# A change to a kernel

A Trainium2 kernel in Tile. Each change is traced through the code before it is run; then its result is given, and at the end why.

## The inputs

From the reference program:

~~~python
D_MODEL = 1024
BATCH = 1
SEQ = 256
DEPTH = 2
HEAD_DIM = 64
A_HEADS = 4
A_KEY_DIM = 64
A_VAL_DIM = 64
A_CHUNK = 16
B_CHANNELS = 256
B_KERNEL = 31
C_HEADS = 4
C_PATTERNS = ((128, 1), (512, 4), (2048, 16))
C_BLOCK = 64
D_HEADS = 4
D_KV_HEADS = 2
D_HALF_WINDOW = 128
ROPE_THETA = 500000.0
ROPE_DIM = HEAD_DIM // 4
FFN_DIM = 2816
N_EXPERTS = 8
TOP_K = 2
EXPERT_DIM = 3584
MOE_BLOCK = 128
A_WIDTH = A_HEADS * A_VAL_DIM
B_WIDTH = B_CHANNELS
C_WIDTH = C_HEADS * HEAD_DIM
D_WIDTH = D_HEADS * HEAD_DIM
MIX_WIDTH = A_WIDTH + B_WIDTH + C_WIDTH + D_WIDTH
IN_SIZES = (A_HEADS * A_KEY_DIM, A_HEADS * A_KEY_DIM, A_HEADS * A_KEY_DIM, A_WIDTH, A_WIDTH,
            B_CHANNELS, B_CHANNELS,
            C_WIDTH, C_WIDTH, C_WIDTH,
            D_WIDTH, D_KV_HEADS * HEAD_DIM, D_KV_HEADS * HEAD_DIM)
IN_WIDTH = sum(IN_SIZES)
DEEPNORM_ALPHA = (2 * DEPTH) ** 0.25
DEEPNORM_BETA = (8 * DEPTH) ** -0.25
LN_EPS = 1e-5
RMS_EPS = 1e-6
NEG_INF = -1e30
def setup_inputs(seed: int = 0) -> dict:
    key = jax.random.key(seed)
    ks = jax.random.split(key, 24)
    nrm = lambda k, shape, scale: jax.random.normal(k, shape, jnp.float32) * scale
    n_dense = (DEPTH + 1) // 2
    n_moe = DEPTH // 2
    return {
        "x": nrm(ks[0], (BATCH, SEQ, D_MODEL), 1.0),
        "c": nrm(ks[1], (BATCH, D_MODEL), 1.0),
        "positions": jnp.broadcast_to(jnp.arange(SEQ, dtype=jnp.int32), (BATCH, SEQ)),
        "w_ada": nrm(ks[2], (DEPTH, D_MODEL, 6 * D_MODEL), 0.1 * D_MODEL ** -0.5),
        "b_ada": nrm(ks[3], (DEPTH, 6 * D_MODEL), 0.01),
        "w_in": nrm(ks[4], (DEPTH, D_MODEL, IN_WIDTH), D_MODEL ** -0.5),
        "w_out": nrm(ks[5], (DEPTH, MIX_WIDTH, D_MODEL), DEEPNORM_BETA * MIX_WIDTH ** -0.5),
        "a_lower_bound": nrm(ks[6], (DEPTH, A_HEADS * A_KEY_DIM), 0.5),
        "a_norm_w": 1.0 + nrm(ks[7], (DEPTH, A_VAL_DIM), 0.02),
        "b_conv_w": nrm(ks[8], (DEPTH, B_KERNEL, B_CHANNELS), B_KERNEL ** -0.5),
        "b_conv_b": nrm(ks[9], (DEPTH, B_CHANNELS), 0.02),
        "b_norm_w": 1.0 + nrm(ks[10], (DEPTH, B_CHANNELS), 0.02),
        "b_norm_b": nrm(ks[11], (DEPTH, B_CHANNELS), 0.02),
        "d_sink": nrm(ks[12], (DEPTH, D_HEADS), 1.0),
        "ln_w": 1.0 + nrm(ks[13], (DEPTH, 2, D_MODEL), 0.02),
        "ln_b": nrm(ks[14], (DEPTH, 2, D_MODEL), 0.02),
        "ffn_w_up": nrm(ks[15], (n_dense, D_MODEL, 2 * FFN_DIM), D_MODEL ** -0.5),
        "ffn_w_down": nrm(ks[16], (n_dense, FFN_DIM, D_MODEL), DEEPNORM_BETA * FFN_DIM ** -0.5),
        "moe_router": nrm(ks[17], (n_moe, D_MODEL, N_EXPERTS), D_MODEL ** -0.5),
        "moe_w_up": nrm(ks[18], (n_moe, N_EXPERTS, D_MODEL, 2 * EXPERT_DIM), D_MODEL ** -0.5),
        "moe_w_down": nrm(ks[19], (n_moe, N_EXPERTS, EXPERT_DIM, D_MODEL), DEEPNORM_BETA * EXPERT_DIM ** -0.5),
    }
def setup_inputs(seed=0):
    import zlib
    import numpy as np
    out = dict(_drawn_inputs(seed))
    spreads = {}
    factors = {'b_ada': 3.317,
     'a_lower_bound': 4.691,
     'a_norm_w': 23.037,
     'b_conv_b': 4.759,
     'b_norm_w': 23.973,
     'b_norm_b': 8.0,
     'd_sink': 70.593}
    for name, (base, spread) in spreads.items():
        noise = np.random.default_rng([zlib.crc32(name.encode()), seed]).standard_normal(out[name].shape)
        drawn = base * np.exp(spread * noise) if base else spread * noise
        out[name] = __import__('jax').numpy.asarray(drawn.astype(out[name].dtype))
    for name, factor in factors.items():
        out[name] = (out[name] * factor).astype(out[name].dtype)
    return out
~~~

## The kernel

This version passes the check below. Parts that the changes do not touch are left out, as marked.

~~~python
import math
from contextlib import ExitStack
import numpy as np
import concourse.bass as bass
from concourse import mybir
F32 = mybir.dt.float32
F32R = mybir.dt.float32r
I32 = mybir.dt.int32
U32 = mybir.dt.uint32
U8 = mybir.dt.uint8
AF = mybir.ActivationFunctionType
ALU = mybir.AluOpType
AX = mybir.AxisListType
P = 128
S = 256
NB = S // P
D = 1024
KD = D // P
# ... lines 19 to 21 left out
CONV = 31
# ... lines 23 to 27 left out
NE = 8
EDIM = 3584
FB = 256
NFB = FFN // FB
NEB = EDIM // FB
# ... lines 33 to 36 left out
RING = 10
RAW = 4
KS = ((4, 5, 0, 1, 6, 7, 2, 3), (4, 5, 2, 3, 0, 1, 6, 7))
TAIL = 4
AHEAD = 1
HOLD = 3
PAIRS = 6
# ... lines 44 to 52 left out
MANY = (0, 1, 2)
FEW = (3, 4, 5, 6, 7)
ROWS = (P, P + QD, P, HD, QD, QD, QD, QD)
OVER = 1
LEAD = 4
LAST = 5
# ... lines 59 to 69 left out
        same = (s // (2 * h)) == (u // (2 * h))
# ... lines 71 to 90 left out
def lay_out(i):
# ... lines 92 to 99 left out
    aq, aff, afb, ai, ag, bv, bg, cq, ck, cv = [cols[256 * j:256 * j + 256] for j in range(10)]
# ... lines 101 to 103 left out
    order = np.concatenate([z, aq, ai, cq, ck, dq, dk, dv, cv, ag, bv, bg])
# ... lines 105 to 116 left out
    def up(w, nb):
        lead = w.shape[:-2]
        w = w.reshape(*lead, 2, 4, P, 2, nb, FB)
        k = len(lead)
        return w.transpose(*range(k), k + 4, k, k + 2, k + 1, k + 3, k + 5)
# ... lines 122 to 128 left out
OUTS = {"out": ((S, D), F32)}
def trunk(tc, a, dbg=None):
    nc = tc.nc
    ctx = ExitStack()
    V, A, T, G = nc.vector, nc.scalar, nc.tensor, nc.gpsimd
    const = ctx.enter_context(tc.tile_pool(name="const", bufs=1))
    base = ctx.enter_context(tc.tile_pool(name="base", bufs=1))
    sml = ctx.enter_context(tc.tile_pool(name="sml", bufs=2))
    psm = ctx.enter_context(tc.tile_pool(name="psm", bufs=1, space=bass.MemoryType.PSUM))
    psa = ctx.enter_context(tc.tile_pool(name="psa", bufs=2, space=bass.MemoryType.PSUM))
    def show(name, ap):
        if dbg is not None and name in dbg:
            nc.gpsimd.dma_start(a[name], ap)
    def bank(tag):
        return psm.tile([P, 512], F32, name=tag, bufs=count[tag])
    def acc2():
        return [psa.tile([P, 512], F32, name=f"acc{j}") for j in range(2)]
    mix = ExitStack()
    work = mix.enter_context(tc.tile_pool(name="mix", bufs=1))
    count = {"pa": 2, "pb": 1, "pc": 1, "wp": 4, "hT": 4, "qS": 2, "FL": 2, "qk": 2, "qT": 2, "att": 2, "attT": 2,
             "aff": 2}
    def s4(name, tag, dt=F32):
        return work.tile([P, 1024], dt, name=name, tag=tag, bufs=count.get(tag, 1))
    def s2(name, tag):
        return work.tile([P, 512], F32, name=name, tag=tag, bufs=count.get(tag, 1))
    def s1(name, dt=F32):
        return base.tile([P, 256], dt, name=name, tag="k1", bufs=8)
    lo_, hi_ = slice(0, HD), slice(HD, P)
    sc = work.tile([P, D], F32, name="sc")
    nc.scalar.dma_start(sc, a["c"].to_broadcast([P, D]))
# ... lines 159 to 161 left out
    slots, inv = small[:, 3 * P:4 * P], small[:, 4 * P:4 * P + HR]
    slots2, slots4 = small[:, PACKED:PACKED + P], small[:, PACKED + P:PACKED + 2 * P]
    turns, prior, limits = [small[:, PLACES + NE * j:PLACES + NE * j + NE] for j in range(3)]
    bac = const.tile([P, DEPTH, 6, KD], F32, name="bac")
    nc.scalar.dma_start(bac, a["b_ada_c"])
    x = const.tile([P, NB, D], F32, name="x")
    nc.scalar.dma_start(x, a["x"].rearrange("(b p) d -> p b d", p=P))
    lnc = const.tile([P, DEPTH, 2, 2, KD], F32, name="lnc")
    lbr = work.tile([P, DEPTH, NH], F32, name="lbr")
    mraw = s4("mraw", "FL")[:, 0:(len(LEVELS) + 1) * P].rearrange("p (m t) -> p m t", t=P)
    conv = work.tile([P, DEPTH, 2, CONV + 3], F32, name="conv")
    anw = work.tile([P, DEPTH, HD], F32, name="anw")
    pos = work.tile([P, NB], I32, name="pos")
    bias = work.tile([P, 2, NB, S], F32, name="bias")
    sink = const.tile([P, DEPTH * NH], F32, name="sink")
    rtr = const.tile([P, KD, NE], F32, name="rtr")
# ... lines 178 to 184 left out
    def raw(name):
        return base.tile([P, 2048], F32, name=name, tag="raw", bufs=RAW)
    def split_w(src, name):
        return halves(load_w(src, name), name)
    def load_w(src, name):
        w = raw(name)
# ... lines 191 to 209 stand in the diff
        T.matmul(ps, xl, wh, start=False, stop=last)
    def split(h, lo, src):
        A.copy(h, src)
        return V.tensor_sub(lo, src, h.bitcast(F32))
    def rsqrt(v, eps, n):
        tile_ = lambda nm: s1(nm) if n == S else sml.tile([P, n], F32, name=nm, tag=f"{nm}{n}")
        ve, y, q = tile_("rs_v"), tile_("rs_y"), tile_("rs_q")
        V.tensor_scalar(ve, v, eps, None, op0=ALU.add)
        V.tensor_scalar(y.bitcast(U32), ve.bitcast(U32), 1, None, op0=ALU.logical_shift_right)
        V.tensor_scalar(y.bitcast(I32), y.bitcast(I32), -1.0, float(0x5F3759DF), op0=ALU.mult, op1=ALU.add)
# ... lines 220 to 227 left out
        for _ in range(3):
            V.tensor_mul(q, y, y)
            V.tensor_mul(q, q, ve)
            V.tensor_scalar(q, q, -0.5, 1.5, op0=ALU.mult, op1=ALU.add)
# ... lines 232 to 235 left out
    def affine(name, ps, q, cw, cb, n=P, act=False, into=None):
        t = s2(name, "aff") if into is None else into
        for j in range(4):
            k = 4 * q + j
            sl = slice(j * n, (j + 1) * n)
            if j % 2 or act:
                A.activation(t[:, sl], ps[:, sl], AF.Identity, scale=cw[:, k:k + 1], bias=cb[:, k:k + 1])
            else:
                V.tensor_scalar(t[:, sl], ps[:, sl], cw[:, k:k + 1], cb[:, k:k + 1], op0=ALU.mult, op1=ALU.add)
        return t
    def transposed(src, b, q):
        ps = bank("pa")
# ... lines 248 to 251 left out
    def to_T(src, b, q, hT, cw, cb, act=False):
        t = affine("hTf", transposed(src, b, q), q, cw, cb, act=act)
        h, lo = [u[:, :, b * P:(b + 1) * P] for u in hT[q]]
        return split(h, lo, t.rearrange("p (j t) -> p j t", j=4))
    A.activation(sc, sc, AF.Silu)
    mods = {}
    def ada_steps(todo):
        for l, piece, k in todo:
            if k == 0:
                mods[l, piece] = const.tile([P, KD], F32, name=f"mod{l}{piece}")
# ... lines 262 to 264 left out
            for i in range(2):
                wi = w[:, D * i:D * i + D]
                V.tensor_tensor_reduce(wi, wi, sc, 1.0, 0.0, ALU.mult, ALU.add, c[:, i:i + 1])
            V.scalar_tensor_tensor(c, c, float(piece in (1, 2, 4, 5)), bac[:, l, piece, k:k + 2], op0=ALU.add, op1=ALU.add)
            yield
    ada = ada_steps([(0, p, k) for k in range(0, KD, 2) for p in (1, 0)]
                    + [(*lp, k) for lp in ((0, 2), (0, 4), (0, 3), (0, 5), (1, 1), (1, 0), (1, 2), (1, 4), (1, 3), (1, 5))
                       for k in range(0, KD, 2)])
    def feed(n):
        for _ in range(n):
            next(ada, None)
    def gate_rows(l, piece, c):
        last = (l, piece) == (DEPTH - 1, 5)
        r = (base if last else work).tile([P, D], F32, name=f"gate{l}{piece}", tag="glast" if last else "gate", bufs=1)
        for h in range(2):
            diag = s2("gdiag", "aff")
            V.tensor_mul(diag.rearrange("p (k t) -> p k t", k=4), ident[:, None, :].to_broadcast([P, 4, P]),
                         c[:, 4 * h:4 * h + 4, None].to_broadcast([P, 4, P]))
            ps = bank("pc")
            T.matmul(ps, ones, diag, start=True, stop=True)
            A.copy(r[:, 512 * h:512 * h + 512], ps)
        return r
    def ln_cols(l, j, sc1, sh):
        cw, cb = [const.tile([P, KD], F32, name=f"{n}{l}{j}") for n in ("cw", "cb")]
# ... lines 289 to 292 left out
    def residual(b, y, g1):
        t = s4("ln_t", "qk")
        st = sml.tile([P, 2, 6], F32, name="bn_st")
        for q in range(2):
            n = slice(512 * q, 512 * q + 512)
            V.tensor_mul(t[:, n], y[q], g1[:, n])
            V.scalar_tensor_tensor(x[:, b, n], x[:, b, n], ALPHA, t[:, n], op0=ALU.mult, op1=ALU.add)
# ... lines 300 to 302 left out
        return mv, rsqrt(mv[:, 1:2], LN_EPS, 1)
    def normalise(b, mv, r):
        xh = s4("ln_xh", "qT")
        return xh, V.tensor_scalar(xh, x[:, b], mv[:, 0:1], r, op0=ALU.subtract, op1=ALU.mult)
    def norm_affine(l, j, xn, scale=1.0):
        for q in range(2):
            n = slice(512 * q, 512 * q + 512)
            wb = []
            for r in range(2):
                t = base.tile([P, 512], F32, name="lnr", tag="lnr", bufs=2)
                nc.gpsimd.dma_start(t, a["ln"][l, j, r:r + 1, n].to_broadcast([P, 512]))
                if scale != 1.0:
                    G.tensor_scalar(t, t, scale, None, op0=ALU.mult)
                wb.append(t)
            for b in range(NB):
                G.tensor_mul(x[:, b, n], xn[b][:, n], wb[0])
                G.tensor_add(x[:, b, n], x[:, b, n], wb[1])
    cos = work.tile([P, NB, HR], F32, name="cos")
    sin = work.tile([P, NB, HR], F32, name="sin")
    def rotary_tables():
# ... lines 323 to 335 left out
        for c in (c1, c2, c3):
            V.scalar_tensor_tensor(an, n_f, -c, an, op0=ALU.mult, op1=ALU.add)
        lim = 3.1415925
        V.tensor_scalar(an, an, lim, -lim, op0=ALU.min, op1=ALU.max)
        A.activation(sin, an, AF.Sin)
        A.activation(an, an, AF.Abs)
        V.tensor_scalar(an, an, -1.0, math.pi / 2, op0=ALU.mult, op1=ALU.add)
        A.activation(cos, an, AF.Sin)
    lbt = const.tile([P, NH], F32, name="lbt")
    direction = const.tile([P, 2], F32, name="direction")
    for j, rows in enumerate((lo_, hi_)):
# ... lines 347 to 349 left out
    def lower_bounds():
# ... lines 351 to 355 left out
        A.activation(e, e, AF.Exp)
# ... lines 357 to 362 left out
        V.tensor_scalar(omlb, lbt, -1.0, 1.0, op0=ALU.mult, op1=ALU.add)
    masks = work.tile([P, len(LEVELS) + 1, P], U8, name="masks")
    cu = work.tile([P, S + 2 * PAD], F32, name="cu")
    cup = work.tile([P, 2, S + 2 * PAD], F32R, name="cup")
    for e in (0, PAD + S):
        V.memset(cu[:, e:e + PAD], 0.0)
        for i in range(2):
            A.activation(cup[:, i, e:e + PAD], ident[:, 0:PAD], AF.Copy, scale=0.0)
    def mixer(l, hT, meanwhile):
        def weights(chunk):
            for q in range(2):
                w = early if (l, chunk, q) == (0, 0, 0) else load_w(a["w_in"][l, chunk, q], "win")
                for j, w in enumerate(halves(w, "win")):
                    for i in range(2):
                        yield 4 * q + 2 * j + i, [t[:, 512 * i:512 * i + 512] for t in w]
            feed(PROJ[l])
        def tokens(chunk, out):
            ac = acc2()
# ... lines 381 to 387 left out
        def channels(chunk):
            ac = [acc2() for _ in range(2)]
# ... lines 390 to 441 left out
        for what in ORDER[l]:
# ... lines 443 to 452 left out
        for what in "abc":
# ... lines 454 to 456 left out
    def project_out(l, yT):
# ... lines 458 to 461 left out
        def step(k, b, w, hs=range(2)):
            wh, wl = w
# ... lines 464 to 467 left out
        ws = {}
# ... lines 469 to 479 left out
    def group_a_gates(l, pz):
        F, U = s4("gF", "FL"), s4("gU", "U")
# ... lines 482 to 518 left out
        ps = [products(b, U, W) for b in range(NB)]
# ... lines 520 to 566 left out
    def group_b(l, yh, yl):
        y = s2("cy", "cy").rearrange("p (j t) -> p j t", j=2)
        wj = lambda t: conv[:, l, 0, t:t + 1]
        wp = work.tile([P, 2, CONV], F32R, name="conv_w")
        split(wp[:, 0], wp[:, 1], conv[:, l, 1, 0:CONV])
        ps = bank("pc")[:, 0:S]
# ... lines 573 to 586 left out
        ps = bank("pa").rearrange("p (b n) -> p b n", b=NB)
# ... lines 588 to 598 left out
        ps = bank("pa").rearrange("p (j t) -> p j t", j=2)
# ... lines 600 to 605 left out
    def group_cd(l, qk, vc, put):
# ... lines 607 to 630 left out
        for h in range(NH):
            heads.append((0, h // 2, 2 + h // 2, (lo_, hi_)[h % 2], lambda sb, h=h: vc[:, sb, h * HD:(h + 1) * HD]))
        for h in range(NH):
            kv = h // 2
            heads.append((1, h % 2, 2, (lo_, hi_)[kv],
                          lambda sb, kv=kv: qk[1][:, sb, 384 + kv * HD:384 + (kv + 1) * HD]))
        for g in range(2):
            y = s2("ycd", "ycd").rearrange("p (b n) -> p b n", b=NB)
            for b in range(NB):
                ls = sml.tile([P, NH], F32, name="ls")
                pairs = (((0, 2), (1, 3)), ((0, 1), (2, 3)))[g]
                ac = acc2()
                pT = []
                for i, pair in enumerate(pairs):
                    hs = slice(pair[0], pair[1] + 1, pair[1] - pair[0])
                    ps = ac[i].rearrange("p (h t) -> p h t", h=2)
                    for j, h in enumerate(pair):
                        ti, qc, kc, rows, _ = heads[4 * g + h]
                        T.matmul(ps[:, j], qv[ti][rows, qc, b * P:(b + 1) * P], qv[ti][rows, kc, :], start=True, stop=True)
                    s = s2("att", "att").rearrange("p (h t) -> p h t", h=2)
                    mx, nm = [sml.tile([P, 2], F32, name=n) for n in ("mx", "nm")]
                    for j in range(2):
                        V.tensor_tensor_reduce(s[:, j], ps[:, j], bias[:, g, b], 0.125, -3e38, ALU.add, ALU.max, mx[:, j:j + 1])
# ... lines 654 to 657 left out
                    for j, h in enumerate(pair):
                        A.activation(s[:, j], s[:, j], AF.Exp, bias=nm[:, j:j + 1], accum_out=ls[:, h:h + 1])
                    if g == 1:
                        es = sml.tile([P, 2], F32, name="es")
                        V.tensor_add(es, sk, nm)
                        A.activation(es, es, AF.Exp)
                        V.tensor_add(ls[:, hs], ls[:, hs], es)
                    pt = bank("pb")
# ... lines 666 to 668 left out
                    pT.append(s2("attT", "attT"))
                    A.copy(pT[i], pt)
                    yield
                po = bank("pb")
                for i, pair in enumerate(pairs):
                    for j, h in enumerate(pair):
# ... lines 675 to 682 left out
    def glu_up(ws, *rows):
        ps = [bank("pa") for _ in rows]
        for i, w in enumerate(ws):
            for k in (2 * i, 2 * i + 1):
                wh, wl = [t[:, 512 * (k % 2):512 * (k % 2) + 512] for t in w]
                for p, x_ in zip(ps, rows):
                    mm3(p, *x_(k), wh, wl, k == 0, k == KD - 1)
        return [glu_finish(glu_gate(p)) for p in ps]
    def glu_gate(p):
        g = s1("g_act")
# ... lines 693 to 705 stand in the diff
            T.transpose(ps2[:, j * P:(j + 1) * P], g[:, j * P:(j + 1) * P], ident)
        gh, gl = [s1(n, F32R).rearrange("p (j t) -> p j t", j=2) for n in ("g_h", "g_l")]
        split(gh, gl, ps2[:, 0:FB].rearrange("p (j t) -> p j t", j=2))
        return gh, gl
    def glu_down(ac, g, wd, first, last):
        gh, gl = g
        for h in range(2):
            n = slice(512 * h, 512 * h + 512)
            for j in range(2):
                wh, wl = wd[j]
                mm3(ac[h], gh[:, j], gl[:, j], wh[:, n], wl[:, n], first and j == 0, last and j == 1)
    def up_weights(src):
        for q in range(2):
            yield from split_w(src[q], "wup")
    def ffn(hT):
        accs = [acc2() for _ in range(NB)]
        rows = [lambda k, tb=slice(b * P, (b + 1) * P): [t[:, k % 4, tb] for t in hT[k // 4]] for b in range(NB)]
        def downs(f, gs):
            wd = split_w(a["f_dn"][f], "fdn")
            for b in range(NB):
                glu_down(accs[b], gs[b], wd, f == 0, f == NFB - 1)
        prev = None
        for f in range(NFB):
            gs = glu_up(up_weights(a["f_up"][f]), *rows)
            if prev is not None:
                downs(f - 1, prev)
            prev = gs
            feed(FEED[f])
            if f == 5:
# ... lines 735 to 746 stand in the diff
        many, few = blocks_of(*MANY), blocks_of(*FEW)
        rest, end = many[LEAD:], (len(few) - LAST) / len(few)
# ... lines 749 to 759 stand in the diff
        nc.sync.dma_start(ring[n % RING], a["m_up"][e, f, i] if i < 2 else a["m_dn"][e, f])
    def start_fetching():
        for i in range(RING):
            ring.append(raw("ring") if i < RAW else work.tile([P, 2048], F32, name="rawb", bufs=RING - RAW))
            fetch(i)
    def moe(xn, cw, cb, g2):
        lg = sml.tile([P, NB, NE], F32, name="lg")
        of = const.tile([P, 4 * NB, NE], F32, name="of")
        ind, gate, rank = [of[:, NB * j:NB * j + NB] for j in range(3)]
        V.tensor_copy(of[:, 4 * NB - 1], slots[:, 0:NE])
        tops = []
        for b in range(NB):
            hf = [affine("hTr", transposed(xn[b], b, q), q, cw, cb) for q in range(2)]
            ps = bank("pc")
            for k in range(KD):
                T.matmul(ps[:, 0:NE], hf[k // 4][:, (k % 4) * P:(k % 4 + 1) * P], rtr[:, k], start=k == 0, stop=k == KD - 1)
            V.tensor_copy(lg[:, b], ps[:, 0:NE])
# ... lines 777 to 782 left out
            o2 = sml.tile([P, 2, NE], F32, name="oh2")
            for j in range(2):
                V.tensor_scalar(o2[:, j], slots[:, 0:NE], tf[:, j:j + 1], None, op0=ALU.is_equal)
            V.tensor_add(ind[:, b], o2[:, 0], o2[:, 1])
            tops.append((top, o2))
        show("d_lg", lg)
        ps = bank("pc")
        T.matmul(ps[:, 0:NE], tri, ind[:, 0], start=True, stop=True)
# ... lines 791 to 794 left out
        V.tensor_copy(of[:, 2 * NB:3 * NB + 1], ps[:, 0:24].rearrange("p (b e) -> p b e", e=NE))
        cnt = const.tile([P, 3, NE], I32, name="cnt")
        def gates():
            for b, (top, o2) in enumerate(tops):
# ... lines 799 to 801 left out
                A.activation(d, d, AF.Sigmoid)
# ... lines 803 to 805 left out
        pairs.extend(work.tile([P, 2, 1024], F32R, name=f"pair{i}") for i in range(PAIRS))
        accs = [t for _ in range(2) for t in acc2()]
        def columns(t, n, at=0):
            return t[:, at:at + KD * n * 2].rearrange("p (k t j) -> p k t j", k=KD, j=2)
        xes = [columns(work.tile([P, KD * P * 2], F32R, name=f"xe{i}"), P) for i in range(2)]
        xls = [work.tile([P, KD * HD], F32, name=f"xl{i}") for i in range(2)]
        xov = work.tile([P, KD * QD], F32, name="xov")
        pTs, pTl = [[work.tile([P, NB, P], F32, name=f"{n}{i}") for i in range(2)] for n in ("pT", "pTl")]
        pTo = work.tile([P, NB, P], F32, name="pTo")
        inT = const.tile([P, 5 * NB, NE], F32, name="inT")
        def take_turns():
            key = sml.tile([P, NE], F32, name="key")
            V.scalar_tensor_tensor(key, of[:, 3 * NB], float(NE), prior, op0=ALU.mult, op1=ALU.add)
            big = s1("big").rearrange("p (m e) -> p m e", e=NE)
            V.tensor_tensor(big[:, 0:NE], key[:, None, :].to_broadcast([P, NE, NE]), key[:, :, None].to_broadcast([P, NE, NE]), op=ALU.is_gt)
            place_ = sml.tile([P, NE], F32, name="place")
            V.tensor_reduce(place_, big[:, 0:NE], axis=AX.X, op=ALU.add)
            one = s1("one")[:, 0:NE * NE].rearrange("p (m e) -> p m e", e=NE)
            V.tensor_tensor(one, turns[:, :, None].to_broadcast([P, NE, NE]), place_[:, None, :].to_broadcast([P, NE, NE]), op=ALU.is_equal)
            for h in range(2):
                o = of[:, 4 * h:4 * h + 4]
                big = s1("big").rearrange("p (j m e) -> p j m e", j=4, e=NE)
                V.tensor_mul(big, o[:, :, None, :].to_broadcast([P, 4, NE, NE]), one[:, None].to_broadcast([P, 4, NE, NE]))
                V.tensor_reduce(inT[:, 4 * h:4 * h + 4], big, axis=AX.X, op=ALU.add)
            V.tensor_scalar(inT[:, 4 * NB:5 * NB], inT[:, 2 * NB:3 * NB], float(-P), None, op0=ALU.add)
            V.tensor_copy(cnt[:, 1:3], inT[:, 3 * NB:3 * NB + 2])
            fit = sml.tile([P, NE], F32, name="fit")
            V.tensor_tensor(fit, inT[:, 3 * NB], limits, op=ALU.is_le)
            V.tensor_reduce(place_[:, 0:1], fit, axis=AX.X, op=ALU.min)
            V.tensor_copy(cnt[:, 0, 0:1], place_[:, 0:1])
            who.extend(nc.values_load(cnt[0:1, 2, q:q + 1], engines=[mybir.EngineType.SP], min_val=0, max_val=NE - 1) for q in range(NE))
        def of_turn(q, r):
            t = inT if q or r else of
            return [[t[:, j + b, q:q + 1] for b in range(NB)] for j in ((4 if r else 2) * NB, 0, NB)]
        def rows(q, r, n, xe, xr, tag="pc"):
            rank, ind, _ = of_turn(q, r)
            sel = work.tile([P, NB, P], F32, name="sel")
            for b in range(NB):
                V.tensor_scalar(sel[:, b, 0:n], slots[:, 0:n], rank[b], ind[b], op0=ALU.is_equal, op1=ALU.mult)
            yield
            for h in range(2):
                ps = bank(tag)
                for k in range(4):
                    kk = 4 * h + k
                    for b in range(NB):
                        T.matmul(ps[:, k * n:(k + 1) * n], xn[b][:, kk * P:(kk + 1) * P], sel[:, b, 0:n], start=b == 0, stop=b == NB - 1)
                yield from LAG
                t = affine("xef", ps, h, cw, cb, n, into=None if xr is None else xr[:, 4 * h:4 * h + 4].rearrange("p k t -> p (k t)"))
                if xe is not None:
                    split(*[xe[:, 4 * h:4 * h + 4, :, j] for j in range(2)], t[:, 0:4 * n].rearrange("p (k t) -> p k t", k=4))
        def back(q, r, n, pT):
            rank, _, gate = of_turn(q, r)
            ids = {P: slots, HD: slots2, QD: slots4}[n]
            wgt = work.tile([P, NB, P], F32, name="wgt")
            for b in range(NB):
                V.tensor_scalar(wgt[:, b], ids, rank[b], gate[b], op0=ALU.is_equal, op1=ALU.mult)
            yield
            ps = bank("pc").rearrange("p (k t) -> p k t", k=4)
            for b in range(NB):
                T.transpose(ps[:, b], wgt[:, b], ident)
            yield from LAG
            V.tensor_copy(pT, ps[:, 0:NB])
        def lies(n, h):
            return slice(0, P) if n == P else slice(HD * h, HD * h + HD)
        def taken_out(n, ac):
            ys = [base.tile([P, 512], F32, name="y_e", tag="lnr", bufs=2) for _ in range(2)] if n == P else [work.tile([P, 512], F32, name="y_f", bufs=2)] * 2
            for h in range(2):
                p = lies(n, h)
                V.tensor_mul(ys[h][p], ac[h if n == P else 0][p], g2[p, 512 * h:512 * h + 512])
            return ys
        def scatter(n, ys, pT):
            for h in range(2):
                c, p = slice(512 * h, 512 * h + 512), lies(n, h)
                for b in range(NB):
                    ps = bank("pc")
# ... lines 881 to 896 stand in the diff
            pf = bank("pb")[:, 0:4 * n]
            for c in range(4 // m):
                T.transpose(pf[:, c * P:(c + 1) * P], s[:, c * P:(c + 1) * P], ident)
            pf = pf.rearrange("p (u j t) -> p u j t", u=2, j=2) if n == QD else pf.rearrange("p (j u t) -> p u j t", u=2, j=2)
            g = s1("pk_g")[:, 0:2 * n].rearrange("p (j t) -> p j t", j=2)
            A.activation(g, pf[:, 0], AF.Silu)
            V.tensor_mul(g, g, pf[:, 1])
            return g
        def tiled_down(n, ac, g, wd, first, last):
            if n == QD:
                for h in range(2):
                    for j in range(2):
                        i = 2 * h + j
                        T.matmul(ac[n * i:n * i + n], g[:, j], wd[:, D * j + 512 * h:D * j + 512 * h + 512], start=first, stop=last)
            else:
                for j in range(2):
# ... lines 913 to 962 stand in the diff
                while queue and next(queue[0], queue) is queue:
                    queue.pop(0)
        def drain():
            while queue:
                tick()
        def small_place(t, n):
            return t[:, 0:KD * n].rearrange("p (k t) -> p k t", k=KD)
        def place_of(q):
            if q in MANY:
                i = MANY.index(q) % 2
                return P, xes[i], pTs[i]
            i = FEW.index(q) % 2
            return ROWS[q], small_place(xls[i], ROWS[q]), pTl[i]
        def prepare(q, r, n, to, pT):
# ... lines 977 to 983 stand in the diff
                parts[q] = [(n, to, accs[0:2] if n == P else accs[2:3])]
            parts[OVER].append((QD, small_place(xov, QD), accs[3:4]))
            def prepare_turn(q):
                coming[q] = prepare(q, 0, *place_of(q))
                queue.append(coming[q])
# ... lines 989 to 1010 stand in the diff
                nc.sync.dma_start(ln[:, r], a["ln"][1, 1, r:r + 1, :].to_broadcast([P, D]))
            mv = sml.tile([P, NB, 2], F32, name="bn_mv2")
            for b in range(NB):
                st = sml.tile([P, 2, 6], F32, name="bn_st")
                for h in range(2):
                    c = slice(512 * h, 512 * h + 512)
                    if n:
                        p = lies(n, h)
                        ps = bank("pa")
                        T.matmul(ps, pT[p, b], ys[h][p], start=True, stop=True)
                        V.tensor_add(x[:, b, c], x[:, b, c], ps)
                    V.bn_stats(st[:, h], x[:, b, c])
                V.bn_aggr(mv[:, b], st)
            r = rsqrt(mv[:, :, 1], LN_EPS, NB)
            for b in range(NB):
                for h in range(2):
                    c = slice(512 * h, 512 * h + 512)
                    V.scalar_tensor_tensor(x[:, b, c], x[:, b, c], mv[:, b, 0:1], ln[:, 0, c], op0=ALU.subtract, op1=ALU.mult)
                    V.scalar_tensor_tensor(x[:, b, c], x[:, b, c], r[:, b:b + 1], ln[:, 1, c], op0=ALU.mult, op1=ALU.add)
                    (nc.sync if h else nc.scalar).dma_start(a["out"][b * P:(b + 1) * P, c], x[:, b, c])
        def alone(q, *ns):
            parts = []
            for r, n in enumerate(ns):
                to = xes[r] if n == P else small_place(xls[r], n)
# ... lines 1035 to 1041 stand in the diff
        def any_turn(q, n, kinds=((P, P), (P, HD), (P,), (HD,))):
            most = S if not q else min(S, 2 * S // q)
            if len(kinds) == 1:
                alone(q, *kinds[0])
                return
            over_ = sum(kinds[1])
# ... lines 1048 to 1054 left out
        def one_after_the_other():
            kept, plan[:] = plan[:], one_by_one()
            for q in range(NE):
                any_turn(q, nc.values_load(cnt[0:1, 1, q:q + 1], min_val=0, max_val=S))
            finish()
            plan[:] = kept
        for _ in rows(0, 0, P, xes[0], None, "pa"):
            pass
# ... lines 1063 to 1073 stand in the diff
    src = [x[:, b] for b in range(NB)]
    for l in range(DEPTH):
        hT = halves_T(f"hT{l}")
        last = {}
        for q in range(2):
            if l == 0:
# ... lines 1080 to 1085 left out
        if l > 0:
            held.extend([done] + [last[0, 1]] * HOLD)
# ... lines 1088 to 1098 left out
        ys = accs
        xn = []
        if l == 0:
            hT = halves_T("hTf")
            for b in range(NB):
                t, done = normalise(b, *residual(b, ys[b], g1))
                xn.append(t)
                last = [to_T(t, b, q, hT, cw, cb) for q in range(2)]
            held.extend([done] + [last[0]] * HOLD)
        else:
            st = [residual(b, ys[b], g1) for b in range(NB)]
            mix.close()
            work = ctx.enter_context(tc.tile_pool(name="moe", bufs=1))
            count = {"pa": 2, "pb": 1, "pc": 1, "qk": 1, "qT": 2, "aff": 2}
            start_fetching()
            xn, done = zip(*[normalise(b, *st[b]) for b in range(NB)])
            held.extend([done[-1]] * (2 * AHEAD))
        norm_affine(l, 0, xn, ALPHA if l == DEPTH - 1 else 1.0)
        show(f"d_x{l}", x)
        if l == 0:
# ... lines 1119 to 1121 left out
            src, done = zip(*[normalise(b, *residual(b, accs[b], g2)) for b in range(NB)])
            done = done[-1]
# ... lines 1124 to 1128 left out
def kernel(**inputs):
    import concourse.bacc as bacc
    import concourse.tile as tile
    from concourse.bass_utils import run_bass_kernel_spmd
# ... lines 1133 to 1135 left out
    for k, (shape, dt) in OUTS.items():
# ... lines 1137 to 1141 left out
~~~

## The check

Each version is built for the chip and then run in the instruction-level simulator with its race detector on. The run must end, and the outputs must be finite and agree with the reference within bounds. A version can fail by a data race, a semaphore race, a deadlock, NaN or inf, wrong values, a read of memory that it has not written, or a refusal by the build. The simulator fills memory that was never written with NaN and refuses most reads of bytes that still belong to an earlier tile. Tile gives a tile its slot at its first write; tiles of one tag take their slots in the order in which the code first writes them, while other ready work may be reordered; a deadlock over slots is found when the kernel is built.

## Change 1, to the kernel above

~~~diff
--- before.py
+++ after.py
@@ -191,19 +191,15 @@
         nc.sync.dma_start(w, src)
         return w
     held = []
-    def halves(w, name, at=None):
+    def halves(w, name):
         out = []
         for j in range(2):
-            wj = w[:, 1024 * j:1024 * j + 1024]
-            if at is not None:
-                pair = pairs[taken[0] % PAIRS]
-                taken[0] += 1
-            else:
-                pair = work.tile([P, 2, 1024], F32R, name=f"{name}{j}", tag="wp", bufs=count["wp"])
-            with tc.issue_after(held.pop(0).ins) if held else ExitStack():
-                split(pair[:, 0], pair[:, 1], wj)
-            out.append((pair[:, 0], pair[:, 1]))
+            out.append(half(w, j, work.tile([P, 2, 1024], F32R, name=f"{name}{j}", tag="wp", bufs=count["wp"])))
         return out
+    def half(w, j, pair):
+        with tc.issue_after(held.pop(0).ins) if held else ExitStack():
+            split(pair[:, 0], pair[:, 1], w[:, 1024 * j:1024 * j + 1024])
+        return pair[:, 0], pair[:, 1]
     def mm3(ps, xh, xl, wh, wl, first, last):
         T.matmul(ps, xh, wh, start=first, stop=False)
         T.matmul(ps, xh, wl, start=False, stop=False)
@@ -693,13 +689,6 @@
         A.activation(g, p[:, 0:FB], AF.Silu)
         V.tensor_mul(g, g, p[:, FB:2 * FB])
         return g
-    def glu_products(ws, x_):
-        p = bank("pa")
-        for i, w in enumerate(ws):
-            for k in (2 * i, 2 * i + 1):
-                wh, wl = [t[:, 512 * (k % 2):512 * (k % 2) + 512] for t in w]
-                mm3(p, *x_(k), wh, wl, k == 0, k == KD - 1)
-        return glu_gate(p)
     def glu_finish(g):
         ps2 = bank("pb")
         for j in range(2):
@@ -735,12 +724,6 @@
                 mods["gate"] = gate_rows(0, 5, mods[0, 5])
         downs(NFB - 1, prev)
         return accs
-    def parts_in(order):
-        for k in range(len(order) + 2):
-            if k < len(order):
-                yield from ((*order[k], i) for i in range(2))
-            if k >= 2:
-                yield (*order[k - 2], 2)
     def blocks_of(*turns_):
         return [(q, f) for q in turns_ for f in range(NEB)]
     def lanes_merged():
@@ -749,11 +732,54 @@
         at = [((i + 0.5) / len(rest) * end, 0, b) for i, b in enumerate(rest)]
         at += [((i + 0.5) / len(few), 1, b) for i, b in enumerate(few)]
         return many[:LEAD] + [b for _, _, b in sorted(at)]
+    def in_lanes():
+        got = {w + k: [] for w in "UGD" for k in "mfo"}
+        out = []
+        def put_(s, what, k):
+            for q, f in got[what + k]:
+                out.append((s, what, q, f, int(k == "o")))
+                if what != "D":
+                    got["UGD"["UGD".index(what) + 1] + k].append((q, f))
+            got[what + k] = []
+        order = lanes_merged()
+        for s in range(len(order) + 2):
+            q, f = order[s] if s < len(order) else (None, None)
+            if q in MANY:
+                got["Um"].append((q, f))
+                if q == OVER:
+                    got["Uo"].append((q, f))
+                gated, ready = got["Gm"], got["Dm"]
+                got["Gm"], got["Dm"] = [], []
+                put_(s, "U", "m")
+                fresh, got["Gm"] = got["Gm"], gated
+                put_(s, "G", "m")
+                later, got["Dm"] = got["Dm"], ready
+                put_(s, "D", "m")
+                got["Gm"], got["Dm"] = fresh, later
+            else:
+                put_(s, "G", "f")
+                put_(s, "G", "o")
+                put_(s, "U", "o")
+                if q is not None:
+                    got["Uf"].append((q, f))
+                put_(s, "U", "f")
+                put_(s, "D", "f")
+                put_(s, "D", "o")
+                put_(s, "D", "m")
+                put_(s, "G", "m")
+        assert not any(got.values())
+        return out
+    def in_turn(q, n=1):
+        return [(k, what, q, k - lag, i) for k in range(NEB + 2) for lag, what in enumerate("UGD") for i in range(n) if 0 <= k - lag < NEB]
+    def parts_of(what):
+        return {"U": (0, 1), "G": (), "D": (2,)}[what]
+    def parts_in(program):
+        return list(dict.fromkeys((q, f, i) for _, what, q, f, _ in program for i in parts_of(what)))
     def one_by_one():
-        return [p for q in range(NE) for p in parts_in(blocks_of(q))]
-    plan = list(parts_in(lanes_merged()))
+        return [p for q in range(NE) for p in parts_in(in_turn(q))]
+    plan = parts_in(in_lanes())
     assert all(q == 0 for q, _, _ in plan[:RING]) and plan[:RING] == one_by_one()[:RING]
-    ring, pairs, who, taken = [], [], [], [0]
+    ring, pairs, who = [], [], []
     def fetch(n):
         q, f, i = plan[n]
         e = who[q] if q else 0
@@ -881,16 +907,24 @@
                     T.matmul(ps, pT[p, b], ys[h][p], start=True, stop=True)
                     yield from LAG
                     V.tensor_add(x[:, b, c], x[:, b, c], ps)
-        def tiled_sums(n, ws, xr):
+        def up_products(n, ws, xr):
+            ps = bank("pa")
+            if n == P:
+                for i, w in enumerate(ws):
+                    for k in (2 * i, 2 * i + 1):
+                        wh, wl = [t[:, 512 * (k % 2):512 * (k % 2) + 512] for t in w]
+                        mm3(ps, xr[:, k, :, 0], xr[:, k, :, 1], wh, wl, k == 0, k == KD - 1)
+                return ps
             m = P // n
             w = 512 // m
-            ps = bank("pa")
             for k in range(KD):
                 for i in range(m):
                     c = 512 * (k % 4) + w * i
                     T.matmul(ps[n * i:n * i + n, 0:w], xr[:, k], ws[k // 4][:, c:c + w], start=k == 0, stop=k == KD - 1)
-            s = s2("pk", "aff")[:, 0:w]
-            A.copy(s, ps[:, 0:w])
+            return ps[:, 0:w]
+        def tiled_take(ps):
+            s = s2("pk", "aff")[:, 0:ps.shape[1]]
+            A.copy(s, ps)
             return s
         def tiled_gate(n, s):
             m = P // n
@@ -913,50 +947,71 @@
                     for h in range(2):
                         T.matmul(ac[n * h:n * h + n], g[:, j], wd[:, D * j + 512 * h:D * j + 512 * h + 512],
                                  start=first and j == 0, stop=last and j == 1)
-        def split_part(q, f, i):
-            n = plan.index((q, f, i))
-            return ahead[n] if n in ahead else halves(ring[n % RING], "wup" if i < 2 else "mdn", True)
-        def over_with(q, f, i):
-            n = plan.index((q, f, i))
-            if n + RING < len(plan):
-                fetch(n + RING)
-        def used(q, f, which, parts, do):
-            split_ = [w for i in which for w in split_part(q, f, i)] if any(p[0] == P for p in parts) else None
-            tiled = any(p[0] < P for p in parts)
-            if not tiled:
-                for i in which:
-                    over_with(q, f, i)
-            tiles = [ring[plan.index((q, f, i)) % RING] for i in which]
-            out = [do(p, split_ if p[0] == P else tiles) for p in parts]
-            if tiled:
-                for i in which:
-                    over_with(q, f, i)
-            return out
-        def steps(order, parts, at=lambda *step: None):
-            taken[0] = 2 * AHEAD
-            ups, gs = {}, {}
-            def up(p, ws):
-                return glu_products(ws, lambda k: (p[1][:, k, :, 0], p[1][:, k, :, 1])) if p[0] == P else tiled_sums(p[0], ws, p[1])
-            def gate_(q, u):
-                return [glu_finish(v) if p[0] == P else tiled_gate(p[0], v) for p, v in zip(parts[q], u)]
-            for k in range(len(order) + 2):
-                if k < len(order):
-                    q, f = order[k]
+        def run(program, parts, at=lambda *step: None):
+            many = lambda op: parts[op[2]][op[4]][0] == P
+            uses = {}
+            for o, op in enumerate(program):
+                for i in parts_of(op[1]):
+                    uses.setdefault(plan.index((op[2], op[3], i)), []).append(o)
+            todo = []
+            for n, os in uses.items():
+                os = [o for o in os if many(program[o])]
+                todo += [(n, j, os[0], os[-1]) for j in range(2)] if os else []
+            split_, done, left = {}, set(), [min(uses), 0]
+            ahead = list(first) if min(uses) == 0 else []
+            def released(n, o):
+                if all(p <= o for p in uses[n]):
+                    done.add(n)
+                while left[0] in done:
+                    if left[0] + RING < len(plan):
+                        fetch(left[0] + RING)
+                    left[0] += 1
+            def split_until(step, o):
+                while left[1] < len(todo):
+                    t = left[1]
+                    n, j, first, _ = todo[t]
+                    if program[first][0] > step or t >= PAIRS and todo[t - PAIRS][3] > o:
+                        return
+                    if t == len(ahead):
+                        ahead.append(half(ring[n % RING], j, pairs[t % PAIRS]))
+                    split_.setdefault(n, []).append(ahead[t])
+                    left[1] += 1
+                    if j:
+                        released(n, max([o] + [p for p in uses[n] if many(program[p])]))
+            sums, gs = {}, {}
+            before = None
+            for o, op in enumerate(program):
+                s, what, q, f, r = op
+                n, xr, ac = parts[q][r]
+                if s != before:
+                    at("next", q, f)
+                    before = s
+                if what == "G":
+                    u = sums.pop((q, f, r))
+                    gs[q, f, r] = glu_finish(u) if n == P else tiled_gate(n, u)
+                    continue
+                if what == "U" and r == 0:
                     at("up", q, f)
-                    ups[k] = used(q, f, (0, 1), parts[q], up)
-                if 1 <= k <= len(order):
-                    gs[k - 1] = gate_(order[k - 1][0], ups.pop(k - 1))
-                if k >= 2:
-                    q, f = order[k - 2]
-                    of_part = {id(p): g for p, g in zip(parts[q], gs.pop(k - 2))}
-                    def down(p, ws):
-                        if p[0] == P:
-                            glu_down(p[2], of_part[id(p)], ws, f == 0, f == NEB - 1)
-                        else:
-                            tiled_down(p[0], p[2][0], of_part[id(p)], ws[0], f == 0, f == NEB - 1)
-                    used(q, f, (2,), parts[q], down)
-                    at("done", q, f)
-                tick(2)
+                use = [plan.index((q, f, i)) for i in parts_of(what)]
+                if n == P:
+                    split_until(s, o - 1)
+                    ws = [w for i in use for w in split_[i]]
+                else:
+                    ws = [ring[i % RING] for i in use]
+                if what == "U":
+                    ps = up_products(n, ws, xr)
+                elif n == P:
+                    glu_down(ac, gs.pop((q, f, r)), ws, f == 0, f == NEB - 1)
+                else:
+                    tiled_down(n, ac[0], gs.pop((q, f, r)), ws[0], f == 0, f == NEB - 1)
+                for i in use:
+                    if i not in done and (n < P or i in split_):
+                        released(i, o)
+                if what == "U":
+                    split_until(s + 1, o)
+                    sums[q, f, r] = glu_gate(ps) if n == P else tiled_take(ps)
+                elif f == NEB - 1:
+                    at("done", q, r)
         queue = []
         def tick(n=1):
             for _ in range(n):
@@ -977,7 +1032,6 @@
             yield from rows(q, r, n, to if n == P else None, None if n == P else to)
             yield from back(q, r, n, pT)
         def lanes():
-            order = lanes_merged()
             parts, coming = {}, {}
             for q in range(NE):
                 n, to, _ = place_of(q)
@@ -989,22 +1043,29 @@
                 if q == OVER:
                     coming[q] = prepare(q, 1, QD, small_place(xov, QD), pTo)
                     queue.append(coming[q])
+            program = in_lanes()
+            end = program[-1][2]
             def at(step, q, f):
                 lane = MANY if q in MANY else FEW
-                if step == "up" and f == 0:
-                    while coming.get(q) in queue:
+                if step == "next":
+                    tick()
+                elif step == "done":
+                    if q != end:
+                        n, _, ac = parts[q][f]
+                        queue.append(scatter(n, taken_out(n, ac), pTo if f else place_of(q)[2]))
+                else:
+                    if f == 0:
+                        while coming.get(q) in queue:
+                            tick()
+                    if f == 2 and q != lane[-1]:
+                        prepare_turn(lane[lane.index(q) + 1])
+                    if q in MANY:
                         tick()
-                if step == "up" and f == 2 and q != lane[-1]:
-                    prepare_turn(lane[lane.index(q) + 1])
-                if step == "done" and f == NEB - 1 and order[-1] != (q, f):
-                    for i, (n, _, ac) in enumerate(parts[q]):
-                        queue.append(scatter(n, taken_out(n, ac), pTo if i else place_of(q)[2]))
             prepare_turn(FEW[0])
-            steps(order, parts, at)
+            run(program, parts, at)
             drain()
-            q = order[-1][0]
-            n, _, ac = parts[q][0]
-            finish(n, taken_out(n, ac), place_of(q)[2])
+            n, _, ac = parts[end][0]
+            finish(n, taken_out(n, ac), place_of(end)[2])
         def finish(n=None, ys=None, pT=None):
             ln = ring[len(plan) % RING].rearrange("p (r d) -> p r d", r=2)
             for r in range(2):
@@ -1035,7 +1096,7 @@
                 for _ in prepare(q, r, n, to, pTs[r]):
                     pass
                 parts.append((n, to, accs[2 * r:2 * r + 2]))
-            steps(blocks_of(q), {q: parts})
+            run(in_turn(q, len(ns)), {q: parts})
             for (n, _, ac), pT in zip(parts, pTs):
                 for _ in scatter(n, taken_out(n, ac), pT):
                     pass
@@ -1063,11 +1124,10 @@
         gates()
         for _ in back(0, 0, P, pTs[0]):
             pass
-        ahead = {}
-        ahead.update({n: split_part(*plan[n]) for n in range(AHEAD)})
+        first = [half(ring[t // 2], t % 2, pairs[t]) for t in range(2 * AHEAD)]
         take_turns()
         with tc.If(nc.values_load(cnt[0:1, 0, 0:1], min_val=0, max_val=1) > 0) as c:
-            with tc.manual_schedule(engines={mybir.EngineType.PE}):
+            with tc.manual_schedule(engines={mybir.EngineType.PE, mybir.EngineType.Activation, mybir.EngineType.DVE}):
                 lanes()
         with c.Else():
             one_after_the_other()
~~~

### Trace

1. Hunks in order.
   - `halves` loses its `at` path. New `half(w, j, pair)` splits one half into a given F32R pair under `issue_after`.
   - `glu_products` goes.
   - `in_lanes`, `in_turn`, `parts_of` and a new `parts_in` build a program of U/G/D operations. The fetch `plan` comes from it, and `taken` goes.
   - `tiled_sums` becomes `up_products` (tag "pa") plus `tiled_take`, which writes a "pk" tile of tag "aff".
   - `run` replaces `steps`, with its own ring release and pair rotation.
   - `lanes` uses `in_lanes` with `at` hooks that tick.
   - `any_turn`'s `alone` calls `run(in_turn(...))`.
   - `first` holds two early halves.
   - `manual_schedule` now covers PE, Activation and DVE instead of PE alone.

2. Plan prefix. The order opens with LEAD = 4 blocks of turn 0.
   - Step s=0 emits U(0,0). Step s=1 emits U(0,1), then G(0,0). Step s=2 emits U(0,2), G(0,1), D(0,0). This is the many branch with its saved lists.
   - The parts run (0,0,0),(0,0,1),(0,1,0),(0,1,1),(0,2,0),(0,2,1),(0,0,2),(0,3,0),(0,3,1),(0,1,2), which is ten entries.
   - `in_turn(0)` yields U k, G k-1, D k-2, so the same ten. The assert on `RING` closes.

3. Pairs. `first` splits halves t = 0, 1 of `ring[0]` into `pairs[0..1]`, and `ahead = list(first)` is used when `min(uses) == 0`.
   - Inside `split_until` the local `first` shadows nothing needed there, because `ahead` was copied in `run`.
   - A half t reuses `pairs[t % 6]` only if `todo[t - PAIRS][3] <= o`, so a U (4 halves) and a D (2 halves) fit together. The F32R operands reach PE from SBUF, as before.
   - The guard that returns early closes overwriting in program order.

4. Ring release. Is a slot refetched before its last reader? `released(n, o)` needs every use at or before o, and `left[0]` moves over `done` in plan order only.
   - For turn 1, the P use reads pairs and the QD use (`r == 1`) reads `ring` itself. The part is released only after the U o, because `all(p <= o ...)` covers it.
   - This closes at that test.

5. "k1" slots (8). `g_act` lives from U to G, and `g_h`, `g_l` from G to D. At most about one m block is waiting at each stage, and `pk_g` lives within one few step (two when o is present). That is one `g_act` (two across neighbouring steps), two halves and two `pk_g`, under 8. PSUM "pa" (2) is read by `glu_gate` or `tiled_take` right after its matmuls. "pb" is read inside each G.

6. "aff" slots. In the MoE phase `count` holds `"aff": 2`. Writers there in lanes:
   - `s2("pk", "aff")` in `tiled_take`.
   - `t = s2(name, "aff") if into is None else into` for "xef", when `xr` is None. That is the case for n = P, since `prepare` passes `None if n == P else to`.
   - A pk lives from U to the `T.transpose(... s[...])` of `tiled_gate`, now in a later G.

7. How many pk are live at once? A few step emits `G f`, `G o`, `U o`, `U f`, `D f`, and so on. `Uo` is filled when a many step has `q == OVER`. So the few step after any block of turn 1 takes two pk, one for o and one for f. Both stay until the next few step's G. That next step begins with `at("next")`, which is `tick()`, before its G. Any many step in between ticks twice. So ticks do run while both "aff" slots are held.

8. Can a tick then ask for a third "aff" tile? `prepare_turn(2)` is appended at turn 1's f = 2, and turn 2 has n = P, so `rows` calls `affine("xef", ...)` with `into=None`. In `rows`, after the h = 0 affine and its `split`, the loop goes straight to h = 1. There, with no yield, `ps = bank(tag)` takes "pc" (count 1) and PE matmuls write it.

9. Merged order by numbers. Rest block i lies after few index floor(1.7105 i + 0.355): i = 8 after F14, 9 after F15, 10 after F17, 11 after F19, 12 after F20, 13 after F22, 14 after F24, 15 after F26, 16 after F27. Turn 1 is i = 10..23, and its f = 2 is M12.
   - Sequence: F14 M8 F15 M9 F16 F17 M10 F18 F19 M11 F20 M12 F21 F22 M13.
   - Queue: scatter(3) after F14's D, prepare(5) at F16, scatter(0) at F17 (D of (0,13)), prepare(2) at M12.

10. The length L of `LAG` is on left-out lines, so several lengths are tried. A scatter yields 4L times and a prepare 2 + 3L times. A few step ticks once, a many step twice.
    - L = 1: scatter(3) ends in M9. Prepare(5) takes F17, M10, M10, F18, F19. Scatter(0) takes M11, M11, F20, M12. The second M12 tick starts prepare(2). F21 emits the h = 0 matmuls, and then F21's U o and U f take both "aff" slots. F22's tick emits the h = 0 affine, then the h = 1 matmuls.
    - L = 0: prepare(2) starts at M12, and F21's tick runs both halves while F20's two pk are held. Same shape.
    - L = 2: prepare(2) starts at F25. The h = 0 affine falls in M15 with one pk held, which is fine. The h = 1 affine falls in M16's first tick, with F27's two pk held. M16's second tick emits `back`'s transposes into "pc".
    - L = 3: the affines fall in F32 (one pk held) and F33, directly before a G that frees a slot. No cycle there.

11. Follow L = 1 at F22.
    - DVE: the first affine slice (j = 0) needs an "aff" slot; both belong to pk tiles.
    - Those are released by transposes in F22's G f and G o, later on PE.
    - PE has next the h = 1 matmuls into "pc", whose slot is held by the h = 0 tile until the affine reads it.
    - So the affine waits for transposes that stand behind matmuls that wait for the affine.

    With PE, Activation and DVE all held to program order, nothing can be moved ahead to break it.

12. Was the cycle absent before? The old loop ran `up`, then `gate_` for the previous block, then `tick(2)`. Only the newest block's pk was live at a tick, so two slots sufficed. The new split of U and G with the extra o sum is what raises the count to three.

13. Remaining places. `one_after_the_other` uses whole steps without these ticks, and P,P kinds make no pk. `ps.shape[1]` on a sliced tile gives w, 512 // m. `finish` still takes "pa" after `drain`. None of these comes first.

14. Weighing. The slot cycle on "aff" and "pc" is independent of data, because both sides of the `If` are built. It holds for a `LAG` of zero, one or two entries; a longer one could escape by alignment, which leaves some doubt. Space, ring order and pairs showed no fault. The forecast is a deadlock over slots, found at the build.

Verdict before the run: it deadlocks (chance of passing: 22 in 100).

### Result

The version deadlocked.

~~~text
DeadlockException: Deadlock detected!
Tile pc_7677 (needed by I-7678, InstMatmult from kernel.py::877) is waiting for a slot of tag 'pc' (without tag= or offset=, a tile's tag is its name) of pool 'psm' (bufs=1); all of that tag's slots are held by pc_7556.
Tile xef_7670 (needed by I-7671, InstTensorScalarPtr from kernel.py::240) is waiting for a slot of tag 'aff' of pool 'moe' (bufs=2); all of that tag's slots are held by pk_7614, pk_7649.
If the tiles on a line above must be live at the same time, raise bufs= for their tag or give some of them another tag.
  line 1198, in kernel: with tile.TileContext(nc) as tc:
~~~

## Trying a fix

Step 11 found this cycle: xef_7670 lacks an "aff" slot while pk_7614 and pk_7649 hold both, and pc_7677 waits on pc_7556. The pk tiles need slots that a tick never requests; "k1" has eight and sufficient width, so SBUF need not grow.

~~~diff
--- before.py
+++ after.py
@@ -924,5 +924,5 @@
             return ps[:, 0:w]
         def tiled_take(ps):
-            s = s2("pk", "aff")[:, 0:ps.shape[1]]
+            s = s1("pk")[:, 0:ps.shape[1]]
             A.copy(s, ps)
             return s
~~~

The "aff" tag then serves only xef during lanes, so a tick waits for no tiled gate. A pk needs at most 256 columns, the width of a "k1" tile. With two pk, "k1" peaks at seven in lanes; the one-by-one P, HD case reaches eight. That tight count and another deadlock hidden behind this one are the risks. Space totals stay unchanged, so a pass is likelier than not. Chance of passing: 81 in 100.

The patched version gave wrong values.

~~~text
output 0 (1, 256, 1024): relative error 9.893e-02 (under 2e-2 is asked for); farthest at (0, 235, 89): -0.3485078811645508 for 1.513383388519287
~~~

### A second try, on top of the first

The slot deadlock is gone; the run now reaches the output, where a fault it hid gives 9.893e-02 against 2e-2. A few step emits `U f`, `D f`, `D o`, `D m`. After `U f`, `split_until(s + 1, o)` can split the weights of that `D m`. It passes `released` the index of `D m`, which exceeds that of `D o`, so `all(p <= o ...)` counts the raw read of `D o` as past. `fetch` then stands before that read, and `tiled_down` takes a later part's weights. Step 4 examined only the U of turn 1. The `max` line set this off. A repair can count raw readers by the current operation, and P readers as served once both halves are split. `released` is the common place for both callers.

~~~diff
--- before.py
+++ after.py
@@ -961,5 +961,5 @@
             ahead = list(first) if min(uses) == 0 else []
             def released(n, o):
-                if all(p <= o for p in uses[n]):
+                if all(p <= o or many(program[p]) and len(split_.get(n, ())) == 2 for p in uses[n]):
                     done.add(n)
                 while left[0] in done:
@@ -978,5 +978,5 @@
                     left[1] += 1
                     if j:
-                        released(n, max([o] + [p for p in uses[n] if many(program[p])]))
+                        released(n, o)
             sums, gs = {}, {}
             before = None
~~~

A ring slot now stays until every raw read is in the code and both halves are split, so `D o` reads its own weights. Whichever of the two comes last releases it. The delay lasts only to `D o` in the same step, and the parts up to the next many block stay under the ten of `RING`. A second wrong value or a later deadlock could still hide, but the affected 32 rows suit the size of the error. Chance of passing: 87 in 100.

The patched version passed the check.

The pass shows that the ring release was the remaining fault; the patched version was not run on a chip. The patch cures it. "After `U f`" is late: in the F22 case the split already stands after `U o` of F21. The 32 rows rest on the left-out value of `QD`, and their share of the error was not measured. A fetch now waits for `D o`, and "k1" has less room. Counted by last reads, "k1" holds at most five tiles in lanes, not seven. A pk tag of its own would also break the slot cycle if SBUF has the room.

## Why change 1 failed

By the check's text and the message, a tile waits until a slot of its tag is free. Under fixed engine order, no use that frees it may stand behind work that itself waits, directly or through another tile, for that slot. Before the change `gate_` preceded `tick(2)`, leaving xef a slot.

A ring slot may be refetched only once all its raw reads have been issued and its wide uses split. `over_with` used to follow all tiled readers of a part.

On a chip. The build stops while the instructions are being ordered, so no program exists and nothing reaches a chip.

The trace in hindsight. The forecast was right. Steps 7 to 11 decided it. Step 10 tried several lengths because `LAG` stands on left-out lines. The message's tile numbers fit its L = 1 case and rule out L = 0.

Step 4 holds for the U parts of turn 1, where the many `U` always precedes `U o`, but it is false for the D parts: "`all(p <= o ...)` covers it". In F22, after M12, `put_(s, "D", "o")` precedes `put_(s, "D", "m")`. The split for D m already stands after `U o` of F21. Once D f of F22 is issued, `left[0]` passes the part and its slot is refetched before D o reads it. Step 14's "Space, ring order and pairs showed no fault" repeats the error. The deadlock hid this fault until the first try; the wrong values then showed it, and in the patched version `released` counts a many use at a later position only when both halves are split.

Step 5 counts low: in the opening many steps the `G` of one block precedes the `D` of the block before, so four halves are alive, though with two `g_act` that is at most six, still under 8.

To carry over. When a change lets a tile live across a point where queued helpers run, count that tag's live tiles together with the helper's, and check whether the helper meanwhile holds the last slot of another tag, on which the freeing uses wait under a fixed engine order. Where a buffer is released by comparing positions, check that every use at an earlier position has already been issued.
